# A change to a kernel

A Trainium2 kernel in raw Bass. Each change is traced through the code before it is run; then its result is given, and at the end why.

## The inputs

From the reference program:

~~~python
D_MODEL = 1024
BATCH = 1
SEQ = 1024
DEPTH = 1
DEC_BATCH = 8
DEC_SEQ = 1
PAST_LEN = 1024
PAGE_SIZE = 128
N_META = 16
N_HEADS = 8
HEAD_DIM = 64
ATTN_DIM = N_HEADS * HEAD_DIM
IDX_HEADS = 4
IDX_DIM = 64
IDX_SCALE = (IDX_HEADS * IDX_DIM) ** -0.5
TOPK_MAX = 256
CONV_DIM = 512
CONV_WIDTH = 3
D_FF = 2816
FFN_CONV_WIDTH = 3
ROPE_THETA = 10000.0
EPS = 1e-6
Q_BLOCK = 128
IN_SIZES = (ATTN_DIM, ATTN_DIM, ATTN_DIM, IDX_HEADS * IDX_DIM, IDX_DIM, IDX_HEADS,
            CONV_DIM, CONV_DIM, CONV_DIM, D_MODEL, D_MODEL)
IN_COLS = sum(IN_SIZES)
kernel_name = 'hybrid_dsa_shortconv_decode_step'
_drawn_inputs = setup_inputs
def setup_inputs(seed: int = 0) -> dict:
    key = jax.random.key(seed)
    ks = jax.random.split(key, 24)
    n_pages = PAST_LEN // PAGE_SIZE
    n_phys = (DEC_BATCH * n_pages * 5) // 4
    nrm = lambda k, shape, scale=1.0: jax.random.normal(k, shape, jnp.float32) * scale
    page_table = jax.random.permutation(ks[7], n_phys)[:DEC_BATCH * n_pages].reshape(DEC_BATCH, n_pages).astype(jnp.int32)
    return {
        'x_prompt': nrm(ks[0], (BATCH, SEQ, D_MODEL)),
        'x_sample': nrm(ks[1], (DEC_BATCH, DEC_SEQ, D_MODEL)),
        'cache_k': nrm(ks[2], (DEPTH, n_phys, PAGE_SIZE, N_HEADS, HEAD_DIM)),
        'cache_v': nrm(ks[3], (DEPTH, n_phys, PAGE_SIZE, N_HEADS, HEAD_DIM)),
        'cache_kidx': nrm(ks[4], (DEPTH, n_phys, PAGE_SIZE, IDX_DIM)),
        'state_conv': nrm(ks[5], (DEPTH, DEC_BATCH, CONV_WIDTH - 1, CONV_DIM)),
        'state_ffn_conv': nrm(ks[6], (DEPTH, DEC_BATCH, FFN_CONV_WIDTH - 1, D_FF)),
        'page_table': page_table,
        'meta_tokens': nrm(ks[8], (N_META, D_MODEL)),
        'attn_norm_w': 1.0 + nrm(ks[9], (DEPTH, D_MODEL), 0.01),
        'w_in': nrm(ks[10], (DEPTH, D_MODEL, IN_COLS), D_MODEL ** -0.5),
        'q_norm_w': 1.0 + nrm(ks[11], (DEPTH, HEAD_DIM), 0.01),
        'k_norm_w': 1.0 + nrm(ks[12], (DEPTH, HEAD_DIM), 0.01),
        'conv_w': nrm(ks[13], (DEPTH, CONV_WIDTH, CONV_DIM), CONV_WIDTH ** -0.5),
        'w_o_attn': nrm(ks[14], (DEPTH, ATTN_DIM, D_MODEL), ATTN_DIM ** -0.5),
        'w_o_conv': nrm(ks[15], (DEPTH, CONV_DIM, D_MODEL), CONV_DIM ** -0.5),
        'w_merge': nrm(ks[16], (DEPTH, D_MODEL, D_MODEL), D_MODEL ** -0.5),
        'ffn_norm_w': 1.0 + nrm(ks[17], (DEPTH, D_MODEL), 0.01),
        'w_up': nrm(ks[18], (DEPTH, D_MODEL, 2 * D_FF), D_MODEL ** -0.5),
        'ffn_conv_w': nrm(ks[19], (DEPTH, FFN_CONV_WIDTH, D_FF), FFN_CONV_WIDTH ** -0.5),
        'ffn_conv_b': nrm(ks[20], (DEPTH, D_FF), 0.01),
        'w_down': nrm(ks[21], (DEPTH, D_FF, D_MODEL), D_FF ** -0.5),
    }
def setup_inputs(seed=0):
    import zlib
    import numpy as np
    out = dict(_drawn_inputs(seed))
    spreads = {}
    factors = {'attn_norm_w': 4.272,
     'q_norm_w': 64.0,
     'k_norm_w': 38.898,
     'ffn_norm_w': 33.674,
     'ffn_conv_b': 45.814,
     'cache_k': 3.222,
     'cache_v': 3.324,
     'cache_kidx': 3.5}
    for name, (base, spread) in spreads.items():
        noise = np.random.default_rng([zlib.crc32(name.encode()), seed]).standard_normal(out[name].shape)
        drawn = base * np.exp(spread * noise) if base else spread * noise
        out[name] = __import__('jax').numpy.asarray(drawn.astype(out[name].dtype))
    for name, factor in factors.items():
        out[name] = (out[name] * factor).astype(out[name].dtype)
    return out
~~~

## The kernel

This version passes the check below. Parts that the changes do not touch are left out, as marked.

~~~python
from contextlib import ExitStack
import numpy as np
import concourse.bass as bass
from concourse import mybir
F32 = mybir.dt.float32
F32R = mybir.dt.float32r
I32 = mybir.dt.int32
ALU = mybir.AluOpType
ACT = mybir.ActivationFunctionType
AX = mybir.AxisListType
ds = bass.ds
P = 128
D = 1024
KD = D // P
NMETA = 16
TPR = 1040
NS = 8
T = TPR + NS
CH = 352
NCH = 3
TP = CH * NCH
# ... lines 22 to 27 left out
NH, HD = 8, 64
IH = 4
NB = 9
LR = 24
PAGES = 8
# ... lines 33 to 38 left out
TAKEN = -3.0e38
N_KI, N_QI, N_G0, N_KQ, N_V, N_CONV, N_GATE, N_O, N_MERGE, N_UP = 0, 1, 3, 5, 13, 17, 29, 43, 51, 59
# ... lines 41 to 44 left out
C_END = C_SEL + 128
W_AN, W_FN, W_QK, W_CW, W_CS, W_FW, W_FB, W_FS = 0, 8, 16, 24, 36, 100, 166, 188
W_END = W_FS + NF * 16
# ... lines 48 to 54 left out
ROWS = [P] * 8 + [LR]
# ... lines 56 to 62 left out
def build(nc, io):
    ctx = ExitStack()
    with ctx:
        base = -(-nc.sbuf_base // 32) * 32
        arena = ctx.enter_context(nc.sbuf_tensor("arena", [P, (nc.sbuf_usable_end - base) // 4 - 16], F32))
        def at(name, shape, off, dt=F32):
            n = 4
            for s in shape[1:]:
                n *= s
            assert base + off + n <= nc.sbuf_usable_end, (name, off, n)
            return nc.alloc_sbuf_tensor_at(name, shape, dt, offset=base + off)
        R = 4 * TP
# ... lines 75 to 79 left out
        QKT = at("QKT", [P, 8, TP], o1)
# ... lines 81 to 92 left out
        EV = [at(f"EV{b}", [P, TP], o4 + b * R) for b in range(2)]
# ... lines 94 to 100 left out
        RD = at("RD", [32, 1024], o2 + 2 * R)
# ... lines 102 to 108 left out
        RSF = at("RSF", [P, TP], o5 + R)
        RS = RSF[64:80, :]
        CB = at("CB", [P, TP], o5)
        U = at("U", [P, TP + 2], o5 + R)
        TC = [at(f"TC{j}", [P, TP], o5 + 2 * R + 64 + j * R) for j in range(3)]
# ... lines 114 to 117 left out
        CK = at("CK", [P, C_END], oc)
        WV = at("WV", [P, W_END], oc + 4800)
        om = oc + 4800 + 2176
        WI = at("WI", [P, NB, IH], om)
        UT = at("UT", [P, 4, 10], om + 160)
        GT = at("GT", [P, NF, 10], om + 320)
        PT = at("PT", [1, NS * PAGES], om + 1216, I32)
        SM = at("SM", [P, 64], om + 1472)
        M8 = [at(f"M8{j}", [P, 8], om + 1728 + 32 * j) for j in range(2)]
        SELC = [at(f"SELC{j}", [P, 16], om + 1792 + 64 * j) for j in range(2)]
        RT = at("RT", [P, NB], om + 1920)
# ... lines 129 to 145 stand in the diff
        OD = at("OD", [64, 512], 17408)
        AH = at("AH", [P, 4, TP], o1, F32R)
# ... lines 148 to 174 left out
        PS = [ctx.enter_context(nc.psum_tensor(f"PS{b}", [P, NCH, 512], F32)) for b in range(2)]
        PXX = ctx.enter_context(nc.psum_tensor("PX", [P, 2, 512], F32))
        PX = [PXX[:, b, :] for b in range(2)]
# ... lines 178 to 180 left out
        ps_all = [t[:, :, 0:CH] for t in PS]
        ps_c = [t[:, :, 0:CW] for t in PS]
        ps_y = [t[:, :, 0:YW] for t in PS]
        EARLY = (ACC, ROT2[1])
        def v3(ap):
            return ap.rearrange("p (c t) -> p c t", c=NCH)
        ident = CK[:, C_ID:C_ID + P]
# ... lines 188 to 190 left out
        gates_d = nc.dram_tensor("gates", (16, P, TP), F32, kind="Internal").ap()
        q_d = nc.dram_tensor("decode_q", (1, NS * 512), F32, kind="Internal").ap()
        conv_d = nc.dram_tensor("convout", (4, P, TP), F32, kind="Internal").ap()
        def sem(name):
            return ctx.enter_context(nc.semaphore(name))
        w_raw = [sem(f"w_raw{b}") for b in range(2)]
        w_hi = [sem(f"w_hi{b}") for b in range(2)]
        w_lo = [sem(f"w_lo{b}") for b in range(2)]
        mm = [sem(f"mm{b}") for b in range(2)]
        ps_free = [sem(f"ps_free{b}") for b in range(2)]
# ... lines 201 to 206 left out
        r_ev, r_rot, r_cos, r_out, r_ms, r_rt, r_rc, r_bc, r_nrm = (
# ... lines 208 to 211 left out
        sc_mm, sc_relu, sc_acc = sem("sc_mm"), sem("sc_relu"), sem("sc_acc")
        kidx_in = [sem(f"kidx_in{s}") for s in range(NS)]
        qz_c, kip_t, kip_c, di_mm, di_relu, zz_c, zz_t, wds_c, ds_mm, s8_c = (
            sem(s) for s in ("qz_c", "kip_t", "kip_c", "di_mm", "di_relu", "zz_c", "zz_t", "wds_c", "ds_mm", "s8_c"))
        v_t, v_c = sem("v_t"), sem("v_c")
# ... lines 217 to 228 stand in the diff
        d_l, d_p, d_exp, d_t, d_c, d_o, d_at, at_t, at_h, at_l = (
            sem(s) for s in ("d_l", "d_p", "d_exp", "d_t", "d_c", "d_o", "d_at", "at_t", "at_h", "at_l"))
        co_in = [sem(f"co_in{b}") for b in range(4)]
        co_h, co_l, co_lp = sem("co_h"), sem("co_l"), sem("co_lp")
        sg_in = [sem(f"sg_in{b}") for b in range(2)]
# ... lines 234 to 239 left out
        UNITS = [(b, e) for e in range(2) for b in ORDER]
        FREE = 2
        NU = len(UNITS)
# ... lines 243 to 245 left out
        for b, e in UNITS:
            mine = []
            for k0 in range(0, KT_N[b], 4):
                mine.append((_n, k0, min(4, KT_N[b] - k0)))
                _n += 1
# ... lines 251 to 256 stand in the diff
        def _(sp):
            sp.dma_start(PT[:, :], io["page_table"]).then_inc(pt_in, 16)
            sp.dma_start(CK[:, :], io["consts"]).then_inc(const_in, 16)
# ... lines 260 to 262 left out
            def load(n, b):
                sp.dma_start(WRAW[b][:, :, :].rearrange("p k m -> p (k m)"),
                             ws_d[ds(n, 1), :, :].rearrange("a p m -> p (a m)")).then_inc(w_raw[b], 16)
# ... lines 266 to 270 left out
            def indexer_pages(s):
                with sp.Fori(s * PAGES, (s + 1) * PAGES) as j:
                    page = sp.value_load(PT[0:1, ds(j, 1)], min_val=0, max_val=79)
# ... lines 274 to 290 left out
            sp.dma_start(COS2[:, :], io["cos"]).then_inc(rope2_in, 16)
            sp.dma_start(SIN2[:, :], io["sin"]).then_inc(rope2_in, 16)
            sp.dma_start(SELT[:, :, :], io["selt"]).then_inc(rope2_in, 16)
            def weights(n0, n1):
                with sp.Fori(n0 // 2, n1 // 2) as k:
# ... lines 296 to 330 stand in the diff
                sp.dma_start(CRAW[j][:, :], conv_d[j, :, :]).then_inc(co_in[j], 16)
            sp.wait_ge(a_qk, 4 * NU)
# ... lines 333 to 340 stand in the diff
            def out_tiles(m, a, first):
                if not first:
                    sp.wait_ge(o_mix, m + a - 1)
                sp.dma_start(SGA[a][:, :], gates_d[ds(m + a, 1), :, :].rearrange("a p t -> p (a t)")).then_inc(sg_in[a], 16)
                sp.dma_start(SGC[a][:, :], gates_d[ds(m + a + 8, 1), :, :].rearrange("a p t -> p (a t)")).then_inc(sg_in[a], 16)
# ... lines 346 to 384 left out
        def _(pe):
# ... lines 386 to 514 left out
            pe.wait_ge(r_rt, 3)
            v_turn(1, 0, True)
            v_turn(0, 1, False)
            proj(1, 7, XH, XL)
            proj(0, 8, XH, XL)
# ... lines 520 to 530 stand in the diff
                                                start=True, stop=True)
                else:
                    for q in range(8):
# ... lines 534 to 553 stand in the diff
                if u % NB == 0:
                    pe.wait_ge(hd_lo, 6 * i + 3 * e + 3)
                pe.wait_ge(a_max, NU * i + u - 1 + FREE)
                if S_W[b] > 1024:
                    pe.wait_ge(a_o, NU * i + u - 3 + FREE)
# ... lines 559 to 565 left out
            def turn(u, i):
# ... lines 567 to 577 left out
            def pv(u, i, extra=None):
# ... lines 579 to 594 left out
                last.then_inc(a_pv, 1)
            def attend(i, last, extra=None):
                def more(u):
                    return u < NU or not last
# ... lines 599 to 605 stand in the diff
                        qk(u + 3, i)
                    pv(u, i, extra)
                    if decode:
                        pe.wait_ge(d_exp, 1)
# ... lines 610 to 618 stand in the diff
                    nc.tensor.matmul(dst, CK[0:LR, C_E24:C_E24 + 64], S[0:LR, S_OFF[8] + p * P:S_OFF[8] + (p + 1) * P],
                                     start=True, stop=False)
                    nc.tensor.matmul(dst, LD[:, p, :, :].rearrange("p s h -> p (s h)"), ident, start=False, stop=True)
                new = PS[1][0:64, 2, 0:LR]
                nc.tensor.matmul(new, CK[0:LR, C_E24:C_E24 + 64],
                                 S[0:LR, S_OFF[8] + PAST:S_OFF[8] + PAST + 1].to_broadcast([LR, LR]), start=True, stop=False)
                nc.tensor.matmul(new, CK[0:64, C_ID:C_ID + 64], CK[0:64, C_NM:C_NM + LR], start=False, stop=False)
                for j in range(4):
                    last = nc.tensor.matmul(new, QA[:, j, :], QKT[:, j, 8 * P:8 * P + LR], start=False, stop=(j == 3))
# ... lines 628 to 634 stand in the diff
                                                   CK[0:64, C_ID:C_ID + 64])
                    if g == 1:
                        last = nc.tensor.transpose(PX[1][0:LR, 256:320], PD[:, 8 * P:8 * P + LR], CK[0:64, C_ID:C_ID + 64])
                    last.then_inc(d_t, 1)
                pe.wait_ge(d_c, 3)
# ... lines 640 to 657 stand in the diff
            qk(0, 0)
# ... lines 659 to 668 stand in the diff
                        xh, xl = ((AH, AL), (COH, COL))[q]
                        for p, (w, x) in enumerate(((WHI, xh), (WHI, xl), (WLO, xh))):
# ... lines 671 to 773 left out
        def _(act):
            steps = [0]
            def step(ins):
                steps[0] += 1
                ins.then_inc(act_step, 1)
                act.wait_ge(act_step, steps[0])
            def hi(b, k):
                act.wait_ge(w_raw[b], 16 * (k + 1))
                if not (isinstance(k, int) and k == 0):
                    act.wait_ge(mm[b], k)
                nc.scalar.copy(WHI[b][:, :, :], WRAW[b][:, :, :]).then_inc(w_hi[b], 1)
# ... lines 785 to 852 left out
            for u in range(4 * (NB - 2)):
# ... lines 854 to 865 left out
                if u == 3 * NS - 1:
                    act.wait_ge(di_mm, NS)
                    for par in range(2):
                        ins = nc.scalar.activation(RD[:, :].rearrange("p (q r t) -> p r q t", r=2, t=P)[:, par, :, :],
# ... lines 870 to 917 left out
            for c, src in enumerate((PX[0][0:16, 0:CH], PX[1][0:16, 0:CH], PX[0][32:48, 0:CH])):
                nc.scalar.activation(RS[:, c * CH:(c + 1) * CH], src, ACT.Sqrt, bias=eps[0:16, :],
                                     scale=1.0 / HD).then_inc(r_rt, 1)
# ... lines 921 to 935 left out
            act.dma_start(io["o_v"][0:8, :, :].rearrange("t p d -> p t d"), VT[:, 0:8, :]).then_inc(v_saved, 16)
            act.dma_start(io["o_v"][8, 0:32, :], VT[0:32, 8, :]).then_inc(v_saved, 16)
            act.wait_ge(v_t, 12)
# ... lines 939 to 951 stand in the diff
                            else:
# ... lines 953 to 983 stand in the diff
                parts(i, e)
            def parts(i, e):
                rows = slice(e * HD, (e + 1) * HD)
                nc.scalar.copy(HQ[e][rows, 0:TP], QKT[rows, ds(4 + i, 1), :].rearrange("p a t -> p (a t)")).then_inc(hd_hi, 1)
                for half in range(2):
# ... lines 989 to 1017 stand in the diff
                for t, k0, nk in BATCHES[u]:
                    act.wait_ge(a_tm, NBAT * (i + 1) + t + 1)
                    act.wait_ge(a_pv, NU * i + u - 1 + FREE)
                    _t_copy(nc.scalar.copy, PTB[u % 2], PX[t % 2], k0, nk, S_W[b], ROWS[b], a_ta)
# ... lines 1022 to 1032 left out
            def decode_evac():
                act.wait_ge(pool_ready, 2)
                for g in range(2):
                    act.wait_ge(d_t, g + 1)
                    for p in range(4 * g, 4 * g + 4):
                        diagonal = PZ[:, p * 512:p * 512 + 576].rearrange("p (s c) -> p s c", c=72)[:, :, 0:8]
                        ins = nc.scalar.copy(diagonal, PX[g][:, (p % 4) * 64:(p % 4 + 1) * 64].rearrange("p (s h) -> p s h", h=8))
                    ins.then_inc(d_c, 1)
                nc.scalar.copy(PTN[:, :], PX[1][0:LR, 256:320]).then_inc(d_c, 1)
            def attend(i, last):
                for u in range(NU):
                    if u + 2 < NU or not last:
# ... lines 1045 to 1051 stand in the diff
                        act.wait_ge(a_pv, NU * i + FREE)
                        act.sem_inc(held, 1)
                        nc.scalar.copy(VLAST[:, :], VT[0:32, 8, ds(i * P, P)]).then_inc(a_vl, 1)
                        head_parts(i, 1)
                    if u == 8 and not last:
                        head_parts(i + 1, 0)
# ... lines 1058 to 1067 stand in the diff
            act.wait_ge(k_saved, 16)
            act.wait_ge(v_saved, 32)
            for j in range(4):
                act.wait_ge(co_in[j], 16)
                nc.scalar.copy(COH[:, j, :], CRAW[j][:, :]).then_inc(co_h, 1)
# ... lines 1073 to 1093 left out
            nc.scalar.activation(RB[:, :].rearrange("p (c t) -> p c t", c=NCH), ps_c[0], ACT.Sqrt, bias=eps,
                                 scale=1.0 / D).then_inc(n_rt, 1)
            K0 = N_UP // 2
            def gate_half(i, a, first):
# ... lines 1098 to 1102 left out
                nc.scalar.activation(TG[a][:, :], G[a][:, Y0 - 2:NC - 2], ACT.Copy,
                                     scale=WV[:, ds(W_FW + 3 * f, 1)]).then_inc(f_t0, 1)
# ... lines 1105 to 1134 left out
        def _(pool):
            def lo(b, k):
                pool.wait_ge(w_hi[b], k + 1)
                nc.gpsimd.tensor_tensor(WLO[b][:, :, :], WRAW[b][:, :, :], WHI[b][:, :, :].bitcast(F32),
                                        ALU.subtract).then_inc(w_lo[b], 1)
# ... lines 1140 to 1177 left out
            pool.wait_ge(r_rc, 4)
            nc.gpsimd.memset(U[:, 0:2], 0.0).then_inc(pool_step, 1)
# ... lines 1180 to 1200 stand in the diff
                    pool.wait_ge(ps_free[b], k + 1)
# ... lines 1202 to 1208 stand in the diff
                rows, other = slice(e * HD, (e + 1) * HD), slice((1 - e) * HD, (2 - e) * HD)
                pool.wait_ge(hd_hi, 6 * i + 3 * e + 3)
                pool.sem_inc(held, 1)
                nc.gpsimd.tensor_tensor(HQ[e][other, 0:TP], QKT[rows, ds(4 + i, 1), :].rearrange("p a t -> p (a t)"),
                                        HQ[e][rows, 0:TP].bitcast(F32), ALU.subtract).then_inc(hd_lo, 1)
                for half in range(2):
                    pool.wait_ge(hd_lo, 6 * i + 3 * e + 1 + half)
                    pool.sem_inc(held, 1)
                    nc.gpsimd.tensor_tensor(HKL[e][half * HD:(half + 1) * HD, :],
                                            QKT[rows, ds(i, 1), :].rearrange("p a t -> p (a t)"),
# ... lines 1219 to 1254 stand in the diff
            nc.gpsimd.tensor_tensor(COL[:, 2, :], CRAW[2][:, :], COH[:, 2, :].bitcast(F32), ALU.subtract).then_inc(co_lp, 1)
            pool.wait_ge(d_at, 1)
            lo(0, 22)
# ... lines 1258 to 1282 left out
        def _(dve):
            steps = [0]
            def step(ins):
                steps[0] += 1
                ins.then_inc(dve_step, 1)
                dve.wait_ge(dve_step, steps[0])
# ... lines 1289 to 1338 left out
            for b in range(2, NB):
# ... lines 1340 to 1342 left out
                for h in range(IH):
# ... lines 1344 to 1346 left out
                    if h == 0:
                        ins = nc.vector.tensor_scalar(s, r, w, 0.0, ALU.mult, ALU.add)
                    else:
                        ins = nc.vector.scalar_tensor_tensor(out=s, in0=r, scalar=w, in1=s, op0=ALU.mult, op1=ALU.add)
# ... lines 1351 to 1369 left out
            def times_rms(j):
                if j < 0:
# ... lines 1372 to 1390 stand in the diff
                                dve.wait_ge(dve_step, last[x])
                            if what == 0:
                                ins = nc.vector.max(M8[x][0:ROWS[b], :], s)
                            else:
                                ins = nc.vector.match_replace(s, M8[x][0:ROWS[b], :], s, TAKEN)
                            ins.then_inc(dve_step, 1)
                            steps[0] += 1
# ... lines 1398 to 1409 stand in the diff
            def logits(u, i):
                u, i = unit(u, i)
# ... lines 1412 to 1430 left out
            def out(u, i):
                b, e = UNITS[u]
                r = ROWS[b]
                dve.wait_ge(a_exp, NU * i + u + 1)
                nc.vector.reciprocal(SM[0:r, 36 + u:37 + u], SM[0:r, 36 + u:37 + u]).then_inc(a_rc, 1)
                dve.wait_ge(a_rc, NU * i + u + 1)
# ... lines 1437 to 1469 stand in the diff
                step(nc.vector.reduce_max(SM[0:64, 54:55], PS[1][0:64, :, :].rearrange("p c t -> p (c t)")[:, 0:PAST + LR], AX.X))
# ... lines 1471 to 1483 stand in the diff
            dve.wait_ge(a_o, 4 * NU + FREE)
            for h in range(2):
# ... lines 1486 to 1674 left out
    io = {}
    for name, a in arrays.items():
        a = arrays[name] = np.ascontiguousarray(a)
        io[name] = nc.dram_tensor(name, a.shape, mybir.dt.from_np(a.dtype), kind="ExternalInput").ap()
    for name, shape in outs.items():
        io[name] = nc.dram_tensor(name, shape, F32, kind="ExternalOutput").ap()
# ... lines 1681 to 1692 left out
~~~

## The check

Each version is built for the chip and then run in the instruction-level simulator with its race detector on. The run must end, and the outputs must be finite and agree with the reference within bounds. A version can fail by a data race, a semaphore race, a deadlock, NaN or inf, wrong values, a read of memory that it has not written, or a refusal by the build. The simulator fills memory that was never written with NaN and refuses most reads of bytes that still belong to an earlier tile. The race detector takes semaphore waits and drains, with what follows from them, as order. Queue order serves between TensorE's matmuls and transposes, except in the row-tile case below; on another engine it does not order a compute instruction's write after an earlier compute instruction's read, whatever the distance. It also counts as data races, when nothing orders them, two engines on one PSUM bank and 32-partition quadrant, reads included; two matmuls from different row tiles of one tiling mode into one bank and quadrant; and two Pool instructions in which different Q7 cores both read or both write the same 16 partitions, the cores being counted from each operand's start partition. A wait on an engine's compute instruction covers its earlier compute instructions. Most reads of SBUF or PSUM bytes last written under another tensor's name are refused, padding included.

## Change 1, to the kernel above

~~~diff
--- before.py
+++ after.py
@@ -129,17 +129,19 @@
         QPAD = [QS[h][:, TP:NB * P].bitcast(F32) for h in range(IH)]
         PB = [at(f"PB{b}", [P, TP], 97920 + b * R) for b in range(2)]
         PTB = [at(f"PTB{b}", [P, NB, P], 106368 + 4608 * b) for b in range(2)]
-        oh = (115584, 0)
+        oh = (118784, 0)
         HQ = [at(f"HQ{b}", [P, NB * P], oh[b], F32R) for b in range(2)]
         HKH = [at(f"HKH{b}", [P, TP], oh[b] + 4608, F32R) for b in range(2)]
         HKL = [at(f"HKL{b}", [P, TP], oh[b] + 4608 + R, F32R) for b in range(2)]
-        LD = at("LD", [P, PAGES, NS, NH], 128640)
-        QTOK = at("QTOK", [32, 512], 130688)
+        LD = at("LD", [P, PAGES, NS, NH], om + 1984)
+        QTOK = at("QTOK", [32, 512], om + 1984)
+        KR = [at(f"KR{r}", [P, 512], 110592 + 2048 * r) for r in range(8)]
         VLAST = at("VLAST", [32, P], 132736)
         QA = at("QA", [P, 4, 64], 16384)
         RING = [at(f"RING{b}", [P, PAGES, 512], 133824 + 16384 * b) for b in range(2)]
-        QB = at("QB", [P, NS, 512], 166592)
+        QB = [at(f"QB{b}", [P, 512], 97920 + 2048 * b) for b in range(2)]
         AT = at("AT", [P, NB, 512], 183232)
+        GLAST = at("GLAST", [P, TP], 183232)
         PZ = at("PZ", [P, PAGES * NS * 64 + 64], 166592)
         PD = at("PD", [64, TP], 17408)
         PTN = at("PTN", [LR, 64], 21632)
@@ -217,12 +219,13 @@
         c_u, c_t, c_out = sem("c_u"), sem("c_t"), sem("c_out")
         c_dma = sem("c_dma")
         g_dma = [sem(f"g_dma{b}") for b in range(2)]
+        g_last = sem("g_last")
         held = sem("held")
         out_done, k_saved, ki_saved, v_saved = (sem(s) for s in ("out_done", "k_saved", "ki_saved", "v_saved"))
         q_t, q_c, q_dma, qb_in, qa_c, pool_ready = (
             sem(s) for s in ("q_t", "q_c", "q_dma", "qb_in", "qa_c", "pool_ready"))
         ring_in = [[sem(f"ring_in{b}{h}") for h in range(2)] for b in range(2)]
-        qb_rest = sem("qb_rest")
+        qb_odd = sem("qb_odd")
         k_prod, k_red = sem("k_prod"), sem("k_red")
         hd_hi, hd_lo, a_vl, a_qk, a_lg, a_max, a_nm, a_exp, a_rc, a_tm, a_ta, a_pv, a_o = (
             sem(s) for s in ("hd_hi", "hd_lo", "a_vl", "a_qk", "a_lg", "a_max", "a_nm", "a_exp", "a_rc", "a_tm", "a_ta", "a_pv", "a_o"))
@@ -251,6 +254,9 @@
             BATCHES.append(mine)
         NBAT = _n
         assert NBAT % 2 == 0 and NU % 2 == 0
+        KSLOT = [g % 8 if g < 52 else g % 4 for g in range(NS * PAGES)]
+        KPREV = [max([h for h in range(g) if KSLOT[h] == KSLOT[g]], default=None) for g in range(NS * PAGES)]
+        KLAST_HIGH = max(g for g in range(NS * PAGES) if KSLOT[g] >= 4)
         def unit(u, i):
             return (u, i) if u < NU else (u - NU, i + 1)
         @block.sync
@@ -296,35 +302,57 @@
                     for b in range(2):
                         sp.wait_ge(w_lo[b], k)
                         load(2 * k + b, b)
-            weights(6, N_O - 1)
-            sp.wait_ge(w_lo[0], 21)
-            load(N_O - 1, 0)
+            weights(6, N_GATE + 1)
+            def load_when_free(n):
+                sp.wait_ge(w_lo[n % 2], n // 2)
+                load(n, n % 2)
+            def query(s):
+                if s >= 2:
+                    sp.wait_ge(k_prod, PAGES * (s - 1))
+                sp.dma_start(QB[s % 2][:, :], q_d[:, s * 512:(s + 1) * 512].to_broadcast([P, 512])).then_inc((qb_in, qb_odd)[s % 2], 16)
+            def key_page(g):
+                if g % PAGES == PAGES - 1 and PAGES < g < (NS - 1) * PAGES:
+                    query(g // PAGES + 1)
+                if KPREV[g] is not None:
+                    sp.wait_ge(k_red, KPREV[g] + 1)
+                page = sp.value_load(PT[0:1, g:g + 1], min_val=0, max_val=79)
+                c = g // 2 % 4
+                sp.dma_start(KR[KSLOT[g]][:, :], io["cache_k"][ds(page, 1), :, :].rearrange("a p d -> p (a d)")).then_inc(
+                    ring_in[c // 2][c % 2], 16)
+            load_when_free(N_GATE + 1)
+            load_when_free(N_GATE + 2)
+            sp.wait_ge(q_dma, 16)
+            sp.wait_ge(c_dma, 64)
+            key_page(0)
+            query(0)
+            query(1)
+            for g in range(1, 8):
+                key_page(g)
+            load_when_free(N_GATE + 3)
+            g = 8
+            for n in range(N_GATE + 4, N_O):
+                for _ in range(6 if n % 3 else 5):
+                    if g < NS * PAGES:
+                        key_page(g)
+                        g += 1
+                load_when_free(n)
+            while g < NS * PAGES:
+                key_page(g)
+                g += 1
+            sp.wait_ge(mm[1], 21)
             sp.wait_ge(mm[0], 22)
-            sp.wait_ge(q_dma, 16)
-            sp.wait_ge(g_dma[0], 128)
-            def spread_queries(s0, s1, done):
-                sp.dma_start(QB[:, s0:s1, :].rearrange("p s d -> p (s d)"),
-                             q_d[:, s0 * 512:s1 * 512].to_broadcast([P, (s1 - s0) * 512])).then_inc(done, 16)
-            spread_queries(0, 2, qb_in)
-            def pages(cache, s, b, wait=None):
+            def value_pages(s, b, wait=None):
                 for p in range(PAGES):
                     if wait and p % 4 == 0:
                         wait(p // 4)
                     page = sp.value_load(PT[0:1, ds(s * PAGES + p, 1)], min_val=0, max_val=79)
                     sp.dma_start(RING[b][:, p, :],
-                                 cache[ds(page, 1), :, :].rearrange("a p d -> p (a d)")).then_inc(ring_in[b][p // 4], 16)
-            pages(io["cache_k"], 0, 0)
-            spread_queries(2, NS, qb_rest)
-            pages(io["cache_k"], 1, 1)
+                                 io["cache_v"][ds(page, 1), :, :].rearrange("a p d -> p (a d)")).then_inc(ring_in[b][p // 4], 16)
+            for b in range(2):
+                value_pages(b, b)
             with sp.Fori(1, NS // 2) as i:
                 for b in range(2):
-                    pages(io["cache_k"], 2 * i + b, b, lambda h: sp.wait_ge(k_red, 8 * i + 4 * b - 6 + 2 * h))
-            for b in range(2):
-                pages(io["cache_v"], b, b, lambda h: sp.wait_ge(k_red, 26 + 4 * b + 2 * h))
-            with sp.Fori(1, NS // 2) as i:
-                for b in range(2):
-                    pages(io["cache_v"], 2 * i + b, b,
-                          lambda h: sp.wait_ge(a_pv, 2 * NU + 4 + FREE + 9 * (i - 1) + 4 * b + 2 * h))
+                    value_pages(2 * i + b, b, lambda h: sp.wait_ge(a_pv, NU * (i - 1) + 8 * b + 4 * h + 6 + FREE))
             sp.wait_ge(c_dma, 64)
             sp.wait_ge(a_qk, 3 * NU + NB)
             for j in range(4):
@@ -333,8 +361,9 @@
             load(N_O, 1)
             load(N_O + 1, 0)
             sp.wait_ge(a_o, 4 * NU + FREE)
-            for b in range(2):
-                sp.wait_ge(g_dma[b], 128)
+            sp.wait_ge(g_dma[0], 112)
+            sp.wait_ge(g_dma[1], 128)
+            sp.wait_ge(g_last, 16)
             def load_next(n, b, k):
                 sp.wait_ge(w_lo[b], k)
                 load(n, b)
@@ -520,11 +549,11 @@
             v_turn(1, 2, False)
             v_turn(0, 3, False)
             def spread_rms(j):
-                if j == 0:
+                if j == 8:
                     pe.wait_ge(v_c, 12)
                     pe.wait_ge(r_rc, 4)
                 else:
-                    pe.wait_ge(r_nrm, j)
+                    pe.wait_ge(r_nrm, j + 1)
                 if j < 8:
                     for h in range(2):
                         last = nc.tensor.matmul(PX[h][:, :], SELR[64:P, j, :], RSP[64:P, h * 512:(h + 1) * 512],
@@ -534,20 +563,26 @@
                         last = nc.tensor.matmul(PX[0][:, 32 * q:32 * q + 32], SELR[64:P, q, :], RSP[64:P, 1024:TP],
                                                 start=True, stop=True)
                 last.then_inc(r_bc, 1)
+            def turn_queries():
+                pe.wait_ge(r_nrm, 1)
+                for j in range(4):
+                    last = nc.tensor.transpose(PX[1][0:32, j * P:(j + 1) * P], QKT[:, 4 + j, 8 * P:8 * P + 32], ident)
+                last.then_inc(q_t, 1)
             for j in range(12):
                 proj(1 - j % 2, 8 + (j + 1) // 2, XH, XL)
-                if j < 9:
-                    spread_rms(j)
-            pe.wait_ge(r_nrm, 9)
-            for j in range(4):
-                last = nc.tensor.transpose(PX[0][0:32, j * P:(j + 1) * P], QKT[:, 4 + j, 8 * P:8 * P + 32], ident)
-            last.then_inc(q_t, 1)
+                if j == 0:
+                    spread_rms(8)
+                if j == 1:
+                    turn_queries()
+                if j == 2:
+                    pe.wait_ge(q_c, 1)
+                if 2 <= j < 10:
+                    spread_rms(j - 2)
             with pe.Fori(1, 8) as i:
                 proj(1, 13 + i, XH, XL)
                 proj(0, 14 + i, XH, XL)
             pe.wait_ge(ps_free[1], 21)
             pe.wait_ge(ps_free[0], 22)
-            pe.wait_ge(q_c, 1)
             def qk(u, i):
                 u, i = unit(u, i)
                 b, e = UNITS[u]
@@ -599,7 +634,7 @@
                 for u in range(NU):
                     if more(u + 1):
                         turn(u + 1, i)
-                    decode = extra and u == 0 and i == 2
+                    decode = u == 0 and i == 0
                     if decode:
                         decode_logits()
                     elif more(u + 3):
@@ -610,9 +645,8 @@
                         qk(u + 3, i)
                         decode_turn()
             def decode_logits():
-                pe.wait_ge(k_red, 32)
-                pe.wait_ge(a_max, 2 * NU + 2 + FREE)
-                pe.wait_ge(a_o, 2 * NU + FREE)
+                pe.wait_ge(k_red, NS * PAGES)
+                pe.wait_ge(a_max, 2 + FREE)
                 pe.wait_ge(qa_c, 8)
                 for p in range(PAGES):
                     dst = PS[1][0:64, p // 4, (p % 4) * P:(p % 4 + 1) * P]
@@ -628,7 +662,7 @@
                 last.then_inc(d_l, 1)
             def decode_turn():
                 n = sum(len(m) for m in BATCHES[0:2])
-                pe.wait_ge(a_ta, 2 * NBAT + n + FREE)
+                pe.wait_ge(a_ta, n + FREE)
                 for g in range(2):
                     for p in range(4 * g, 4 * g + 4):
                         last = nc.tensor.transpose(PX[g][:, (p % 4) * 64:(p % 4 + 1) * 64], PD[:, p * P:(p + 1) * P],
@@ -640,18 +674,19 @@
             def decode_values(u, i):
                 if u < 2:
                     return None
-                h, k = u % 2, (u - 2) // 2
-                smp = 4 * (i - 2) + k // 2
-                first = i == 2 and u < 4
+                h, k = u % 2, u - 2
+                b, pair = k // 8, k % 8 // 2
+                smp = 2 * i + b
+                first = i == 0 and u < 4
                 if h == 0:
-                    pe.wait_ge(ring_in[smp % 2][k % 2], 64 * (4 + smp // 2 + 1))
+                    pe.wait_ge(ring_in[b][pair // 2], 32 * PAGES + 64 * (i + 1))
                 if first:
                     nc.tensor.matmul(px_dec[h], PTN[:, :], VT[0:LR, 8, h * 256:(h + 1) * 256], start=True, stop=False)
-                for q in range(4):
-                    p = 4 * (k % 2) + q
+                for q in range(2):
+                    p = 2 * pair + q
                     last = nc.tensor.matmul(px_dec[h], PZ[:, (p * NS + smp) * 64:(p * NS + smp + 1) * 64],
-                                            RING[smp % 2][:, p, h * 256:(h + 1) * 256],
-                                            start=(q == 0 and not first), stop=(q == 3))
+                                            RING[b][:, p, h * 256:(h + 1) * 256],
+                                            start=(q == 0 and not first), stop=(q == 1))
                 return last
             pe.sem_inc(a_pv, FREE)
             pe.sem_inc(a_tm, NBAT)
@@ -659,10 +694,8 @@
             qk(1, 0)
             turn(0, 0)
             qk(2, 0)
-            with pe.Fori(0, 2) as i:
-                attend(i, False)
-            attend(2, False, decode_values)
-            attend(3, True, decode_values)
+            for i in range(4):
+                attend(i, i == 3, decode_values)
             def out_part(b, q):
                 for c in range(NCH):
                     for kk in range(4):
@@ -939,13 +972,30 @@
             act.wait_ge(ki_saved, 16)
             def conv(i, first):
                 for a in range(2):
+                    j = 2 * i + a
                     for q in range(3):
                         t = 3 * a + q
                         b = (1 + t) % 2
                         k = 8 + 3 * i + (t + 1) // 2
                         hi(1 - b, k if b == 0 else k + 1)
+                        if q == 2:
+                            act.wait_ge(c_u, j + 1)
+                            if not (first and a == 0):
+                                act.wait_ge(c_dma, 16 * j)
+                            for w in range(3):
+                                nc.scalar.activation(TC[w][:, :], U[:, w:w + TP], ACT.Copy,
+                                                     scale=WV[:, ds(W_CW + 3 * j + w, 1)]).then_inc(c_t, 1)
+                            act.wait_ge(c_t, 4 * j + 3)
+                            for w in range(2):
+                                nc.scalar.activation(TC[w][:, TPR:T], WV[:, ds(W_CS + 16 * j + 8 * w, 8)], ACT.Copy,
+                                                     scale=WV[:, ds(W_CW + 3 * j + w, 1)])
+                            nc.scalar.copy(UT[:, ds(j, 1), :].rearrange("p a t -> p (a t)"), U[:, TPR:TPR + 10]).then_inc(c_t, 1)
+                            if j == 0:
+                                act.wait_ge(q_t, 1)
+                                nc.scalar.copy(QTOK[:, :], PX[1][0:32, :]).then_inc(q_c, 1)
+                                act.wait_ge(q_c, 1)
+                                act.dma_start(q_d.rearrange("a (s d) -> (a s) d", s=NS), QTOK[NMETA:NMETA + NS, :]).then_inc(q_dma, 16)
                         act.wait_ge(mm[b], k + 1)
-                        j = 2 * i + a
                         if not (first and a == 0):
                             if q < 2:
                                 act.wait_ge(c_u, j)
@@ -953,31 +1003,21 @@
                                 act.wait_ge(c_out, j)
                         dst = (EV[0], EV[1], CB)[q]
                         nc.scalar.copy(v3(dst[:, :]), ps_all[b]).then_inc(ps_free[b], 1)
-                    act.wait_ge(c_u, j + 1)
-                    if not (first and a == 0):
-                        act.wait_ge(c_dma, 16 * j)
-                    for w in range(3):
-                        nc.scalar.activation(TC[w][:, :], U[:, w:w + TP], ACT.Copy,
-                                             scale=WV[:, ds(W_CW + 3 * j + w, 1)]).then_inc(c_t, 1)
-                    act.wait_ge(c_t, 4 * j + 3)
-                    for w in range(2):
-                        nc.scalar.activation(TC[w][:, TPR:T], WV[:, ds(W_CS + 16 * j + 8 * w, 8)], ACT.Copy,
-                                             scale=WV[:, ds(W_CW + 3 * j + w, 1)])
-                    nc.scalar.copy(UT[:, ds(j, 1), :].rearrange("p a t -> p (a t)"), U[:, TPR:TPR + 10]).then_inc(c_t, 1)
             for i in range(2):
                 conv(i, i == 0)
             act.wait_ge(c_t, 16)
             act.dma_start(io["o_u"], UT[:, :, :]).then_inc(out_done, 16)
             act.wait_ge(c_u, 4)
-            def gate(b, k, i, first, hk):
+            def gate(b, k, i, hk, dst=None, done=None):
                 if hk is not None:
                     hi(1 - b, hk)
                 act.wait_ge(mm[b], k + 1)
-                if not first:
+                if dst is None:
+                    dst = EV[b]
                     act.wait_ge(g_dma[b], 16 * i)
-                nc.scalar.activation(v3(EV[b][:, :]), ps_all[b], ACT.Sigmoid).then_inc(ps_free[b], 1)
+                nc.scalar.activation(v3(dst[:, :]), ps_all[b], ACT.Sigmoid).then_inc(ps_free[b], 1)
                 act.wait_ge(ps_free[b], k + 1)
-                act.dma_start(gates_d[ds(2 * i + (1 - b), 1), :, :].rearrange("a p t -> p (a t)"), EV[b][:, :]).then_inc(g_dma[b], 16)
+                act.dma_start(gates_d[ds(2 * i + (1 - b), 1), :, :].rearrange("a p t -> p (a t)"), dst[:, :]).then_inc(done or g_dma[b], 16)
             def head_parts(i, e):
                 act.wait_ge(a_qk, NU * i + 1 if e else NU * i - NB)
                 act.sem_inc(held, 1)
@@ -989,29 +1029,25 @@
                     nc.scalar.copy(HKH[e][half * HD:(half + 1) * HD, :],
                                    QKT[rows, ds(i, 1), :].rearrange("p a t -> p (a t)")).then_inc(hd_hi, 1)
             hi(0, 15)
-            act.wait_ge(c_dma, 64)
-            act.wait_ge(q_t, 1)
-            nc.scalar.copy(QTOK[:, :], PX[0][0:32, :]).then_inc(q_c, 1)
-            act.wait_ge(q_c, 1)
-            act.dma_start(q_d.rearrange("a (s d) -> (a s) d", s=NS), QTOK[NMETA:NMETA + NS, :]).then_inc(q_dma, 16)
+            gate(1, 14, 1, None)
+            gate(0, 15, 1, 15)
+            with act.Fori(2, 7) as i:
+                gate(1, 13 + i, i, 14 + i)
+                gate(0, 14 + i, i, 14 + i)
+            hi(0, 21)
+            act.wait_ge(k_red, KLAST_HIGH + 1)
+            act.wait_ge(r_nrm, 9)
             nc.scalar.mul(HQ[0][:, TP:NB * P], CK[:, 0:NB * P - TP], 0.0)
             parts(0, 0)
-            gate(1, 14, 1, False, None)
-            gate(0, 15, 1, False, 15)
-            with act.Fori(2, 7) as i:
-                gate(1, 13 + i, i, False, 14 + i)
-                gate(0, 14 + i, i, False, 14 + i)
-            gate(1, 20, 7, False, 21)
-            gate(0, 21, 7, False, None)
-            act.wait_ge(g_dma[0], 128)
-            act.wait_ge(g_dma[1], 128)
-            act.wait_ge(mm[1], 21)
-            nc.scalar.mul(HQ[1][:, TP:NB * P], CK[:, 0:NB * P - TP], 0.0)
-            step(nc.scalar.mul(QA[:, :, :].rearrange("p j c -> p (j c)"), CK[:, 0:256], 0.0))
-            for j in range(4):
-                for e in range(2):
-                    nc.scalar.copy(QA[e * HD:(e + 1) * HD, j, 2 * j + e:2 * j + e + 57:8],
-                                   QKT[e * HD:(e + 1) * HD, 4 + j, TPR:T]).then_inc(qa_c, 1)
+            gate(1, 20, 7, None)
+            gate(0, 21, 7, None, GLAST, g_last)
+            def queries_apart():
+                nc.scalar.mul(HQ[1][:, TP:NB * P], CK[:, 0:NB * P - TP], 0.0)
+                step(nc.scalar.mul(QA[:, :, :].rearrange("p j c -> p (j c)"), CK[:, 0:256], 0.0))
+                for j in range(4):
+                    for e in range(2):
+                        nc.scalar.copy(QA[e * HD:(e + 1) * HD, j, 2 * j + e:2 * j + e + 57:8],
+                                       QKT[e * HD:(e + 1) * HD, 4 + j, TPR:T]).then_inc(qa_c, 1)
             def t_evac(u, i):
                 u, i = unit(u, i)
                 b, e = UNITS[u]
@@ -1045,7 +1081,7 @@
                         expo(u + 2, i)
                     if u + 1 < NU or not last:
                         t_evac(u + 1, i)
-                    if isinstance(i, int) and i == 2 and u == 0:
+                    if isinstance(i, int) and i == 0 and u == 0:
                         decode_expo()
                         decode_evac()
                     if u == 1:
@@ -1058,10 +1094,12 @@
             act.sem_inc(a_ta, FREE)
             expo(0, 0)
             expo(1, 0)
+            act.wait_ge(g_dma[1], 128)
             t_evac(0, 0)
-            with act.Fori(0, 2) as i:
+            queries_apart()
+            attend(0, False)
+            with act.Fori(1, 3) as i:
                 attend(i, False)
-            attend(2, False)
             attend(3, True)
             hi(1, 21)
             act.wait_ge(a_o, 4 * NU + FREE)
@@ -1180,21 +1218,19 @@
             for i in range(2):
                 for a in range(2):
                     j = 2 * i + a
+                    st = 1 + 2 * j
                     for q in range(3):
                         t = 3 * a + q
                         b = (1 + t) % 2
                         k = 8 + 3 * i + (t + 1) // 2
-                        if q or j == 0:
-                            lo(1 - b, k if b == 0 else k + 1)
+                        lo(1 - b, k if b == 0 else k + 1)
                         if q == 1:
                             pool.wait_ge(ps_free[b], k + 1)
                             if j >= 1:
                                 pool.wait_ge(c_t, 4 * j)
                             nc.gpsimd.tensor_tensor(U[:, 2:TP + 2], EV[0][:, :], EV[1][:, :], ALU.mult).then_inc(c_u, 1)
                     pool.wait_ge(c_t, 4 * j + 4)
-                    st = 1 + 2 * j
                     nc.gpsimd.tensor_tensor(TC[0][:, :], TC[0][:, :], TC[1][:, :], ALU.add).then_inc(pool_step, 1)
-                    lo(b, k + 1)
                     pool.wait_ge(pool_step, st + 1)
                     nc.gpsimd.tensor_tensor(TC[0][:, :], TC[0][:, :], TC[2][:, :], ALU.add).then_inc(pool_step, 1)
                     pool.wait_ge(pool_step, st + 2)
@@ -1202,7 +1238,6 @@
                     nc.gpsimd.tensor_tensor(TC[0][:, :], TC[0][:, :], CB[:, :], ALU.mult).then_inc(c_out, 1)
                     pool.wait_ge(c_out, j + 1)
                     pool.dma_start(conv_d[j, :, :], TC[0][:, :]).then_inc(c_dma, 16)
-            lo(1, 15)
             pool.wait_ge(r_nrm, 9)
             pool.dma_start(io["o_k"], QKT[:, 0:4, :]).then_inc(k_saved, 16)
             def head_lows(i, e):
@@ -1219,36 +1254,31 @@
                                             HKH[e][rows, :].bitcast(F32), ALU.subtract).then_inc(hd_lo, 1)
                 pool.wait_ge(hd_lo, 6 * i + 3 * e + 3)
                 pool.sem_inc(held, 1)
-            with pool.Fori(2, 7) as i:
-                lo(0, 14 + i)
-                lo(1, 14 + i)
-            lo(0, 21)
+            def key_products(g0, g1):
+                for g in range(g0, g1):
+                    s, c = g // PAGES, g // 2 % 4
+                    if g % PAGES == 0:
+                        pool.wait_ge((qb_in, qb_odd)[s % 2], 16 * (s // 2 + 1))
+                    if g % 2 == 0:
+                        pool.wait_ge(ring_in[c // 2][c % 2], 32 * (g // 8 + 1))
+                    nc.gpsimd.tensor_tensor(KR[KSLOT[g]][:, :], KR[KSLOT[g]][:, :], QB[s % 2][:, :], ALU.mult).then_inc(k_prod, 1)
+            lo(0, 15)
+            g = 0
+            for n, pages in zip(range(N_GATE + 2, N_O), (2, 6, 6, 5, 6, 5, 6, 6, 5, 6, 5, 6)):
+                key_products(g, g + pages)
+                g += pages
+                lo(n % 2, n // 2)
             pool.wait_ge(w_lo[0], 22)
+            pool.wait_ge(k_prod, NS * PAGES)
             head_lows(0, 0)
-            def sample(s, b):
-                for p in range(PAGES):
-                    if p % 4 == 0:
-                        pool.wait_ge(ring_in[b][p // 4], 64 * s + 64)
-                        pool.sem_inc(held, 1)
-                    nc.gpsimd.tensor_tensor(RING[b][:, p, :], RING[b][:, p, :],
-                                            QB[:, ds(2 * s + b, 1), :].rearrange("p a d -> p (a d)"),
-                                            ALU.mult).then_inc(k_prod, 1)
-            pool.wait_ge(qb_in, 16)
-            with pool.Fori(0, 2) as i:
-                sample(2 * i, 0)
-                sample(2 * i, 1)
-                pool.wait_ge(k_prod, 32 * i + 16)
-                head_lows(i, 1)
-                pool.wait_ge(qb_rest, 16)
-                sample(2 * i + 1, 0)
-                sample(2 * i + 1, 1)
-                pool.wait_ge(k_prod, 32 * i + 32)
-                head_lows(i + 1, 0)
+            pool.wait_ge(mm[1], 21)
+            pool.wait_ge(mm[0], 22)
             for g in range(2):
                 nc.gpsimd.memset(PZ[:, 2080 * g:2080 * (g + 1)], 0.0).then_inc(pool_ready, 1)
             pool.wait_ge(pool_ready, 2)
-            head_lows(2, 1)
-            head_lows(3, 0)
+            with pool.Fori(0, 3) as i:
+                head_lows(i, 1)
+                head_lows(i + 1, 0)
             head_lows(3, 1)
             lo(1, 21)
             pool.wait_ge(co_h, 3)
@@ -1372,19 +1402,32 @@
                     dve.wait_ge(r_rc, 3)
                     nc.vector.tensor_tensor(RSP[96:112, :], RS, RSP[64:80, :].bitcast(F32), ALU.subtract).then_inc(r_rc, 1)
                     return
-                dve.wait_ge(r_bc, j + 1)
+                dve.wait_ge(r_bc, (j + 1) % 9 + 1)
                 if j < 8:
                     qk = QKT[:, j, 0:1024].rearrange("p (h t) -> p h t", h=2)
                     nc.vector.tensor_tensor(qk, qk, PXX[:, :, :], ALU.mult).then_inc(r_nrm, 1)
                 else:
                     qk = QKT[:, :, 1024:TP]
                     nc.vector.tensor_tensor(qk, qk, PX[0][:, 0:256].rearrange("p (j t) -> p j t", j=8), ALU.mult).then_inc(r_nrm, 1)
-            def topk(blocks, between={}):
+            def heads_rms():
+                dve.wait_ge(r_rt, 3)
+                nc.vector.reciprocal(RS, RS).then_inc(r_rc, 1)
+                dve.wait_ge(r_out, 8)
+            def reduce_pages(g0, g1):
+                for g in range(g0, g1):
+                    dve.wait_ge(k_prod, g + 1)
+                    nc.vector.reduce_sum(LD[:, g % PAGES, g // PAGES:g // PAGES + 1, :].rearrange("p a h -> p (a h)"),
+                                         KR[KSLOT[g]][:, :].rearrange("p (h d) -> p h d", d=HD), AX.X).then_inc(k_red, 1)
+            def topk(blocks, between={}, pages={}):
                 last = {}
                 for turn in range(TOPK // 8):
+                    if turn == between.get("reciprocal"):
+                        heads_rms()
                     if turn in between:
                         times_rms(between[turn])
                     for what in range(2):
+                        if 2 * turn + what in pages:
+                            reduce_pages(*pages[2 * turn + what])
                         for x, b in enumerate(blocks):
                             s = S[0:ROWS[b], S_OFF[b]:S_OFF[b] + S_W[b]]
                             if x in last:
@@ -1398,12 +1441,11 @@
                             last[x] = steps[0]
                 dve.wait_ge(dve_step, steps[0])
             topk([7, 2])
-            dve.wait_ge(r_rt, 3)
-            nc.vector.reciprocal(RS, RS).then_inc(r_rc, 1)
-            dve.wait_ge(r_out, 8)
-            topk([6, 3], {6: -1, 15: 0, 18: 1, 21: 2, 24: 3, 28: 4, 31: 5})
-            topk([5, 4], {2: 6, 5: 7, 8: 8})
-            topk([8])
+            topk([6, 3], {"reciprocal": 3, 9: -1, 18: 8, 25: 0, 28: 1})
+            topk([5, 4], {0: 2, 3: 3, 6: 4, 10: 5, 13: 6, 16: 7}, {52 + x: (x, x + 1) for x in range(12)})
+            rest = [x for x in range(64) if x % 5 != 4]
+            topk([8], {}, {x: (12 + n, 13 + n) for n, x in enumerate(rest)})
+            reduce_pages(12 + len(rest), NS * PAGES)
             for b in range(2, NB):
                 s = S[0:ROWS[b], S_OFF[b]:S_OFF[b] + S_W[b]]
                 nc.vector.tensor_scalar(s, s, 0.5 * TAKEN, NEG, ALU.is_gt, ALU.mult)
@@ -1437,33 +1479,23 @@
                 dve.wait_ge(a_pv, NU * i + u + 1 + FREE)
                 ins = nc.vector.tensor_scalar(AT[0:r, b, ds(i * P + e * HD, HD)], px_out[u % 2][0:r, :],
                                               SM[0:r, 36 + u:37 + u], None, ALU.mult)
-                if isinstance(i, int) and i >= 2 and u >= 2:
+                if u >= 2:
                     od = OD[:, (u % 2) * 256:(u % 2 + 1) * 256]
-                    if i == 2 and u < 4:
+                    if isinstance(i, int) and i == 0 and u < 4:
                         ins = nc.vector.tensor_copy(od, px_dec[u % 2])
                     else:
                         dve.wait_ge(a_o, NU * i + u - 1 + FREE)
                         ins = nc.vector.tensor_tensor(od, od, px_dec[u % 2], ALU.add)
                 ins.then_inc(a_o, 1)
-            def reduce_pages(u, i):
-                k = (u - 2) // 4
-                b, p = k % 2, 2 * ((u - 2) % 4)
-                dve.wait_ge(k_prod, 32 * i + 2 * u - 2)
-                dve.sem_inc(held, 1)
-                for q in range(2):
-                    ins = nc.vector.reduce_sum(LD[:, p + q, ds(4 * i + k, 1), :].rearrange("p a h -> p (a h)"),
-                                               RING[b][:, p + q, :].rearrange("p (h d) -> p h d", d=HD), AX.X)
-                ins.then_inc(k_red, 1)
-            def attend(i, last, keys=False):
+            def attend(i, last):
                 for u in range(NU):
                     if u + 2 < NU or not last:
                         logits(u + 2, i)
                     if u >= 1:
                         out(u - 1, i)
-                    if keys and u >= 2:
-                        reduce_pages(u, i)
-                    if isinstance(i, int) and i == 2 and u == 0:
+                    if isinstance(i, int) and i == 0 and u == 0:
                         decode_max()
+                        dve.wait_ge(g_last, 16)
                 out(NU - 1, i)
             def decode_max():
                 dve.wait_ge(d_l, 1)
@@ -1471,13 +1503,12 @@
                 nc.vector.tensor_scalar(SM[0:64, 56:57], SM[0:64, 54:55], -(HD ** -0.5), None, ALU.mult).then_inc(d_p, 1)
             for s, n in ((a_max, FREE), (a_o, FREE)):
                 dve.sem_inc(s, n)
-            dve.wait_ge(g_dma[0], 128)
-            dve.wait_ge(g_dma[1], 128)
             logits(0, 0)
+            dve.wait_ge(g_dma[0], 112)
             logits(1, 0)
-            with dve.Fori(0, 2) as i:
-                attend(i, False, True)
-            attend(2, False)
+            attend(0, False)
+            with dve.Fori(1, 3) as i:
+                attend(i, False)
             attend(3, True)
             dve.wait_ge(d_exp, 1)
             step(nc.vector.reciprocal(SM[0:64, 58:59], SM[0:64, 57:58]))
~~~

### Trace

1. The diff in order.
   - Addresses: `HQ[0]`, `HKH[0]` and `HKL[0]` move to 118784. `LD` and `QTOK` go to om+1984. New names are `KR` (8 x 2 KiB from 110592), two-slot `QB` at 97920, and `GLAST` on `AT`.
   - Semaphores: `g_last` is added and `qb_rest` becomes `qb_odd`. Tables `KSLOT`, `KPREV` and `KLAST_HIGH` are added.
   - SP: key pages are interleaved with gate weights, and values are reloaded on new `a_pv` counts.
   - PE: the `spread_rms` order becomes 8, 0..7; queries turn into `PX[1]`; decode runs at i=0.
   - ACT: the conv order changes, `QTOK` moves into conv j=0, the last gate goes to `GLAST`, and `queries_apart` is new.
   - Pool: `lo` order, `key_products`, later PZ memset.
   - DVE: `times_rms` and page reductions sit inside `topk`, and OD accumulates in every i.

2. Layout. `KR` covers 110592..126976. Slots 4..7 (118784..126976) lie under `HQ[0]` (118784..123392) and `HKH[0]` (123392..127616). Slots 0..3 lie partly under `PTB` (106368..115584). `HKL[0]` ends at 131840, below `VLAST` at 132736. `PZ` ends at 166592+16640=183232, where `AT` and `GLAST` start. The base `oc` is left out, so the end of `LD` at om+4032 cannot be totalled. The bases `o4` and `o5` are left out too.

3. Is a high slot still in use when `HQ[0]` is written? Pages 40..47 use slots 0..7, 48..51 use 0..3, and 52 on use g%4. So `KLAST_HIGH`=47 and ACT waits `k_red`≥48 before the HQ pad. No later page touches slots 4..7. The PTB overlap closes as well: `t_evac(0,0)` follows `logits(0,0)`, which DVE issues after `k_red` 64, through `expo` and `turn`.

4. Key reload. Page 8 has KPREV 0 and waits `k_red`≥1. Page 51 waits for page 43, page 52 for 48, page 63 for 59. DVE increments `k_red` only after waiting `k_prod` g+1, so both the Pool and DVE uses of the slot precede the DMA.

5. Can pairs on one ring semaphore meet? c=g//2%4 gives pages 0,1 and 8,9 the same semaphore, with waits at 32 and 64. Page 8 is issued after `k_red` 1, hence after Pool passed the 32 wait. For pages 52,53 the earlier pair is 44,45, and KPREV 48 is later than that. The total is 8x32=256, equal to `32 * PAGES`. Value loads add to the same semaphores after SP waits `mm[0]`≥22. That needs `lo(0, 21)`, which Pool issues after every ring wait. Closed.

6. Queries. `query(2)` is issued at g=15 after `k_prod`≥8, and `query(7)` at g=55 after 48. Each therefore finds its `QB` slot read out, and its increment follows the earlier wait on its semaphore. Pool waits 16*(s//2+1). The read of `q_d` follows `q_dma` 16.

7. Weight and page interleave: is there a cycle? Pool page totals before `lo` n=31..42 are 2,8,14,19,25,30,36,42,47,53,58,64. SP totals before load n=33..42 are 13,19,25,30,36,42,47,53,59,64. For n=33, Pool needs pages 12 and 13, so SP must pass load 33. That load waits `w_lo[1]`≥16, which is `lo(1,15)`, already done. For n=34 Pool needs page 19; load 34 waits on `lo(0,16)`, done. The middle n=37 needs pages through 35; load 36 waits on `lo(0,17)`, done. The last, n=42, needs page 63 with `k_red` 60; load 41 waits on `lo(1,19)`, done. Load 42 comes after page 63 and ACT's `hi(0, 21)` precedes its `k_red` wait. The chain never waits on itself.

8. Does DVE supply `k_red` on that path? Pages 0..11 are reduced at half-turns 52..63 of [5,4], after `times_rms(7)` at turn 16. Pool needs `r_nrm` 9 before its first product, and DVE has given it by then. The list `rest` has 64-12=52 entries, covering pages 12..63; the trailing call is empty.

9. PX and conv. `spread_rms(8)` gives `r_bc` 1, and (8+1)%9+1=1. j=0 waits 2, j=7 waits 9. `turn_queries` waits `r_nrm` 1 and writes `PX[1]`; PE waits `q_c` 1 before `spread_rms(0)`. Could ACT's `q_t` wait block PE? ACT has already done `hi(0,10)` and `c_u` 1; PE reaches `turn_queries` after proj(0,9), whose weights Pool made at t=0. `r_nrm` 1 comes from DVE turn 18, needing `r_bc` 1 only. proj(1,9) finds `PS[1]` freed at t=0. No cycle.

10. Pool `lo` order: t=0 gives lo(0,9), then (1,9), (0,10), up to (1,14), then (0,15), and n=31..42 continue to (0,21). None is repeated or skipped. For j≥1 ACT writes TC after `c_dma` 16j and CB after `c_out` j; Pool reads CB after `ps_free`.

11. LD and QTOK share bytes. LD is first written after `k_prod` 1, which follows `qb_in`, which follows `q_dma`. All 64 (page, sample) columns are reduced before `pe.wait_ge(k_red, NS * PAGES)`.

12. EV and GLAST. Seven stores per EV[0] give 112, and the eighth uses `g_last` (counting among the seven `early_gate(0, 2)`, which stores `ROT2[1]`). GLAST is written after `mm[1]` 21 and `mm[0]` 22. DVE waits `g_last` 16 at u=0, before `out(0)` writes AT. EV's later overlays: DVE waits `g_dma[0]` before PB[1], ACT waits `g_dma[1]` before PTB. That is consistent with EV at 102144 and 106368, though `o4` is not printed. Under that reading KR begins exactly where EV ends.

13. Decode at i=0. `decode_logits` needs `a_max` 4 (logits 0 and 1), so `PS[1]` has been read. `qa_c` comes from `queries_apart`, before ACT's `attend(0)`. DVE runs logits(2), whose qk is already queued, then `decode_max`. PE waits `d_exp` before `qk(3)`. `decode_turn` needs the t_evac of units 0 and 1, and ACT did unit 1 before `decode_expo`. Pool readies PZ after `head_lows(0,0)`, before any later head.

14. Values. At u=2..17, k=0..15, b=k//8 and pair=k%8//2. For b=1, half 1, the last reader is u=17, so a count of 18(i-1)+8+4+6+FREE=18i+FREE, as SP waits. For b=0, half 0, it is u=5, count 6. The wait of 256+64(i+1) matches four pages per load. OD is copied at u=2,3 of i=0 and then added, with `a_o` covering the write two units before. OD lies on PD, but PE's PD reads precede that `a_pv`.

15. PSUM. The Trainium skill says engines must be kept apart by bank and quadrant. ACT's PX[1] copy runs while PE is held by `q_c`, and DVE's PX[0] read ended at `r_nrm` 1.

16. Weighing. No fault was found on the printed lines. The riskiest new access is the write of `HQ[0]` and `HKH[0]` over key slots 4..7, closed by `act.wait_ge(k_red, KLAST_HIGH + 1)`. What remains open is unprinted: `oc`, `o4`, `o5` and earlier tenants of 97920. The forecast is a pass.

Verdict before the run: it passes the check (chance of passing: 73 in 100).

### Result

The version passed the check.

## Why change 1 passed

A near version failed with a semaphore race:

~~~text
SemaphoreRace: DVE (I-11876) waits for semaphore $181 g_dma0 >= 112, which can be met by Activation (I-9208) (incremented it to 112) and also by Activation (I-9228) (incremented it to 128): on hardware the wait may pass after either.
~~~

From that version to this one:

~~~diff
--- before.py
+++ after.py
@@ -220,4 +220,5 @@
         c_dma = sem("c_dma")
         g_dma = [sem(f"g_dma{b}") for b in range(2)]
+        g_last = sem("g_last")
         held = sem("held")
         out_done, k_saved, ki_saved, v_saved = (sem(s) for s in ("out_done", "k_saved", "ki_saved", "v_saved"))
@@ -361,6 +362,7 @@
             load(N_O + 1, 0)
             sp.wait_ge(a_o, 4 * NU + FREE)
-            for b in range(2):
-                sp.wait_ge(g_dma[b], 128)
+            sp.wait_ge(g_dma[0], 112)
+            sp.wait_ge(g_dma[1], 128)
+            sp.wait_ge(g_last, 16)
             def load_next(n, b, k):
                 sp.wait_ge(w_lo[b], k)
@@ -1007,5 +1009,5 @@
             act.dma_start(io["o_u"], UT[:, :, :]).then_inc(out_done, 16)
             act.wait_ge(c_u, 4)
-            def gate(b, k, i, hk, dst=None):
+            def gate(b, k, i, hk, dst=None, done=None):
                 if hk is not None:
                     hi(1 - b, hk)
@@ -1016,5 +1018,5 @@
                 nc.scalar.activation(v3(dst[:, :]), ps_all[b], ACT.Sigmoid).then_inc(ps_free[b], 1)
                 act.wait_ge(ps_free[b], k + 1)
-                act.dma_start(gates_d[ds(2 * i + (1 - b), 1), :, :].rearrange("a p t -> p (a t)"), dst[:, :]).then_inc(g_dma[b], 16)
+                act.dma_start(gates_d[ds(2 * i + (1 - b), 1), :, :].rearrange("a p t -> p (a t)"), dst[:, :]).then_inc(done or g_dma[b], 16)
             def head_parts(i, e):
                 act.wait_ge(a_qk, NU * i + 1 if e else NU * i - NB)
@@ -1039,5 +1041,5 @@
             parts(0, 0)
             gate(1, 20, 7, None)
-            gate(0, 21, 7, None, GLAST)
+            gate(0, 21, 7, None, GLAST, g_last)
             def queries_apart():
                 nc.scalar.mul(HQ[1][:, TP:NB * P], CK[:, 0:NB * P - TP], 0.0)
@@ -1494,5 +1496,5 @@
                     if isinstance(i, int) and i == 0 and u == 0:
                         decode_max()
-                        dve.wait_ge(g_dma[0], 128)
+                        dve.wait_ge(g_last, 16)
                 out(NU - 1, i)
             def decode_max():
~~~

The last gate store is the weak point. With `dst` set, `gate` skips `act.wait_ge(g_dma[b], 16 * i)`, so `gate(0, 21, 7, None, GLAST, g_last)` can issue its DMA while the seventh store on `g_dma[0]`, from `EV[0]`, is still in flight. `then_inc(done or g_dma[b], 16)` puts that eighth store on `g_last`. `g_dma[0]` therefore ends at 7 x 16 = 112, and `dve.wait_ge(g_dma[0], 112)`, which stands before `logits(1, 0)`, has one completing increment.

In the near version the eighth store also raised `g_dma[0]`. Nothing orders it after DVE's wait or after the seventh store's increment, so the message names two increments that can meet `>= 112`: I-9208 (to 112) and I-9228 (to 128), the latter likely the `GLAST` store.

The rule is in the message, and the Trainium skill's DMA page supports it: with two DMAs in flight on one semaphore, early increments of the later can fill the count before the earlier has landed. On a chip (not run) DVE could then start `logits(1, 0)` with the store still reading `EV[0]`. That `PB[1]` lies on it is likely; `o4` is not printed. The final waits follow the split: SP takes 112, 128 and `g_last` 16, and DVE takes `g_last` before `out(0)` writes `AT` over `GLAST`.

The trace in hindsight. Step 12 decided it: "Seven stores per EV[0] give 112, and the eighth uses `g_last`" (of the seven on `g_dma[0]`, the first stores `ROT2[1]`). It did not say why a shared semaphore would race, and step 16 ranked the `HQ[0]` overlay as riskier.

Step 7's "For n=34 Pool needs page 19" rests on Pool's wait for each pair of pages. The Pool total before `lo` for n=34 is 19, so `key_products(14, 19)` ends at page 18. Its wait at page 18 counts page 19 too, and SP issues page 18 before load 34 and page 19 after it. The conclusion of no cycle stands. Step 1's "later PZ memset" reads the wrong way: among the heads the memset moves earlier, from after `head_lows` for head (2, 0) to after `head_lows(0, 0)`, as step 13 has it.

Step 2 left `oc`, `o4` and `o5` open, and step 12 rested on an inferred `EV` address. The pass settles in the simulator that the build found space and that no conflict over those bytes was reported; it does not print the addresses.

To carry over. When a change lets one DMA of a counted series skip the wait for its predecessor while another engine waits for the earlier total, check that this DMA has its own semaphore or is ordered after that wait or after the increments that it counts, and that every final total is changed to match.
